# A change to a kernel

A Trainium2 kernel in raw Bass. Each change is traced through the code before it is run; then its result is given, and at the end why.

## The inputs

From the reference program:

~~~python
D_MODEL = 1024
BATCH = 1
SEQ = 1024
DEPTH = 2
DEC_BATCH = 8
DEC_SEQ = 8
PAST_LEN = 1024
PAGE_SIZE = 128
HEAD_DIM = 64
N_EVEN = (DEPTH + 1) // 2
N_ODD = DEPTH // 2
NSA_HEADS = 8
NSA_KV = 2
NSA_REP = NSA_HEADS // NSA_KV
CMP_STRIDE = 16
CMP_BLOCK = 2 * CMP_STRIDE
CMP_HIDDEN = 2 * HEAD_DIM
SEL_BLOCK = 64
N_SELECT = 16
WINDOW = 512
Q_BLOCK = 128
ROPE_DIM = HEAD_DIM // 4
ROPE_THETA = 500000.0
RWKV_HEADS = 8
RWKV_WIDTH = RWKV_HEADS * HEAD_DIM
LORA_W = 64
LORA_A = 64
LORA_G = 128
RWKV_GN_EPS = 64e-5
GLA_HEADS = 4
GLA_DK = D_MODEL // 2 // GLA_HEADS
GLA_DV = D_MODEL // GLA_HEADS
GLA_RANK = 16
GLA_TAU = 16.0
GLA_CHUNK = 64
D_FF = ((8 * D_MODEL // 3 + 255) // 256) * 256
NSA_Q = NSA_HEADS * HEAD_DIM
NSA_KVW = 3 * 2 * NSA_KV * HEAD_DIM
NSA_IN = NSA_Q + NSA_KVW + 3 * NSA_HEADS
RWKV_IN = 3 * RWKV_WIDTH + LORA_W + LORA_A + LORA_G
EVEN_IN = NSA_IN + RWKV_IN
MIX_WIDTH = NSA_Q + RWKV_WIDTH
GLA_KW = GLA_HEADS * GLA_DK
GLA_VW = GLA_HEADS * GLA_DV
~~~

The reference program's inputs, by name, type and shape:

~~~text
x_prompt: float32 [1, 1024, 1024]
x_sample: float32 [8, 8, 1024]
cache_nsa_kv: float32 [1, 80, 128, 4, 2, 64]
cache_nsa_win: float32 [1, 8, 512, 2, 2, 64]
state_rwkv: float32 [1, 8, 8, 64, 64]
state_rwkv_shift: float32 [1, 8, 1792]
state_gla: float32 [1, 8, 4, 128, 256]
page_table: int32 [8, 8]
norm_mix: float32 [2, 1024]
norm_ffn: float32 [2, 1024]
w_in_even: float32 [1, 1024, 3096]
nsa_qnorm: float32 [1, 64]
nsa_knorm: float32 [1, 3, 64]
cmp_w1: float32 [1, 2, 32, 64, 128]
cmp_w2: float32 [1, 2, 128, 64]
cmp_pe: float32 [1, 2, 32, 64]
rwkv_mu: float32 [1, 1792]
rwkv_w0: float32 [1, 512]
rwkv_wB: float32 [1, 64, 512]
rwkv_a0: float32 [1, 512]
rwkv_aB: float32 [1, 64, 512]
rwkv_gB: float32 [1, 128, 512]
rwkv_kk: float32 [1, 512]
rwkv_ka: float32 [1, 512]
rwkv_rk: float32 [1, 8, 64]
rwkv_ln_w: float32 [1, 512]
rwkv_ln_b: float32 [1, 512]
w_out_even: float32 [1, 1024, 1024]
w_in_odd: float32 [1, 1024, 3088]
gla_gate_up: float32 [1, 16, 512]
gla_gate_b: float32 [1, 512]
gla_norm: float32 [1, 256]
w_out_odd: float32 [1, 1024, 1024]
ffn_gate: float32 [2, 1024, 2816]
ffn_up: float32 [2, 1024, 2816]
ffn_down: float32 [2, 2816, 1024]
~~~

## The kernel

This version passes the check below. Parts that the changes do not touch are left out, as marked.

~~~python
from contextlib import ExitStack
import numpy as np
import concourse.bass as bass
from concourse import mybir
F32 = mybir.dt.float32
F32R = mybir.dt.float32r
I32 = mybir.dt.int32
BF16 = mybir.dt.bfloat16
ALU = mybir.AluOpType
ACT = mybir.ActivationFunctionType
AX = mybir.AxisListType.X
ds = bass.ds
# ... lines 13 to 38 left out
        "ones": np.ones((P, P)),
        "upto": (c64 >= t64) * 1.0,
        "upto8": (c64 >= t64) * same8 * 1.0,
        "bcol": np.broadcast_to((np.arange(8)[:, None] == c64[0][None, :] // 8) * 1.0, (P, 8, 64)),
        "brow": (t64 // 8 == np.arange(8)[None, :]) * 1.0,
        "scan": np.broadcast_to(np.where(np.arange(TOK) < NP, np.arange(TOK) % 64, np.arange(TOK) % 8)[None, :] != 0, (P, TOK)) * 1.0,
        "blk": (i[:, None] // 64 == i[None, :] // 64) * 1.0,
        "causal": np.where(i[None, :] <= i[:, None], 0.0, NEG),
        "window": np.where(i[None, :] > i[:, None], 0.0, NEG),
        "cmpmask": np.where(16 * np.arange(NCMP)[None, None, :] + 31 <= (i[:, None] + 128 * np.arange(8)[None, :])[:, :, None], 0.0, NEG),
        "seen": (i[:, None] >= 31) * 1.0,
        "id2": (t64 == c64) * 1.0,
        "below": (c64 < t64) * 1.0,
        "above": (c64 > t64) * 1.0,
        "below8": (c64 < t64) * same8 * 1.0,
        "above8": (c64 > t64) * same8 * 1.0,
        "smask": np.where(np.arange(8)[None, :] <= i[:, None] % 8, 0.0, NEG),
        "swmask": np.where(np.arange(8)[None, :] > i[:, None] % 8, 0.0, NEG),
        "selmap": ((16 * i[:, None] <= 64 * np.arange(NSEL)[None, :] + 63) & (16 * i[:, None] + 31 >= 64 * np.arange(NSEL)[None, :]) & (i[:, None] < NCMP)) * 1.0,
        "samerow": ((i[:, None] // 32 == i[None, :] // 32) & (i[:, None] % 8 == i[None, :] % 8)) * 1.0,
        "blkid": np.broadcast_to(np.arange(NSEL)[None, :] * 1.0, (P, NSEL)),
    }
    half = 8
    inv = (np.float32(500000.0) ** (-np.arange(half, dtype=np.float32) / np.float32(half))).astype(np.float32)
    pos = np.concatenate([np.arange(NP), 1024 + np.arange(NS) % SS, np.zeros(64)]).astype(np.float32)
    ang = pos[:, None] * inv[None, :]
    rope = np.concatenate([np.cos(ang), np.sin(ang)], axis=1).reshape(9, P, 16).transpose(1, 0, 2)
    parts["rope"] = rope
    return {k: np.ascontiguousarray(v, dtype=np.float32) for k, v in parts.items()}
GLA_CONST = ("ident", "ones", "upto", "upto8", "bcol", "brow", "scan")
PARAMS = (("mix", 16), ("ffn", 16), ("mu", 14), ("w0", 4), ("a0", 4), ("kk", 4), ("ka", 4), ("rk", 4),
          ("lnw", 4), ("lnb", 4), ("gb", 4), ("gn", 2), ("eps", 1), ("gneps", 1))
def names(**items):
    return type("Names", (), items)()
def spare_products(pe, out, left, right, n):
    for _ in range(n):
        pe.matmul(out, left, right, start=True, stop=True)
class Counted:
    def __init__(self, sem):
        self.sem = sem
        self.waited = {}
    def mark(self, instruction):
        instruction.then_inc(self.sem, 1)
    def next(self, engine, n=1):
        who = str(engine.engine)
        self.waited[who] = self.waited.get(who, 0) + n
        engine.wait_ge(self.sem, self.waited[who])
class Signal(Counted):
    def __init__(self, nc, ctx, name):
        Counted.__init__(self, ctx.enter_context(nc.semaphore(name)))
def signals(nc, ctx, prefix, listed):
    return names(**{n: Signal(nc, ctx, prefix + n) for n in listed.split()})
def allocate(nc, ctx):
    sb = lambda name, shape: ctx.enter_context(nc.sbuf_tensor(name, shape, F32))
    sem = lambda n: ctx.enter_context(nc.semaphore(n))
    param = sb("param", [P, sum(n for _, n in PARAMS)])
    col, at = {}, 0
    for name, n in PARAMS:
        col[name] = param[:, at:at + n]
        at += n
    with ExitStack() as whole:
        resid = whole.enter_context(nc.sbuf_tensor("resid", [P, KT, TOK], F32))
    low = ctx.enter_context(nc.sbuf_tensor("resid_low", [P, KT, TOK], F32R))
    g = names(nc=nc, param=param, col=col, resid=resid, resid_low=low, mean=sb("mean", [P, P]))
# ... lines 103 to 108 stand in the diff
    g.out_sems = names(**{n: sem("wo_" + n) for n in ("here0", "here1")})
    g.ps = ctx.enter_context(nc.psum_tensor("ps", [P, 8, 512], F32))
    return g
def allocate_mixer(g, ctx, shapes):
    sb = lambda name, shape: ctx.enter_context(g.nc.sbuf_tensor(name, shape, F32))
    layer = g.layer
    const = sb(f"const{layer}", [P, sum(int(np.prod(s[1:])) for s in shapes.values())])
    items, at = {}, 0
    for name, s in shapes.items():
        n = int(np.prod(s[1:]))
        v = const[:, at:at + n]
        items[name] = v.rearrange("p (a b) -> p a b", b=s[2]) if len(s) == 3 else v
        at += n
    with ExitStack() as whole:
        act = whole.enter_context(g.nc.sbuf_tensor(f"act{layer}", [P, KT, TOK], F32))
    act_high = None
    if layer == 0:
        ctx.enter_context(g.nc.sbuf_tensor("act_place", [P, KT, TOK], F32))
    else:
        act_high = ctx.enter_context(g.nc.sbuf_tensor("act_high", [P, KT, TOK], F32R))
    m = names(nc=g.nc, next_sum=g.next_sum, next_square=g.next_square, const=const, resid_low=g.resid_low, resid_stored=g.resid_stored, spilled=g.spilled, out_here=(g.out_sems.here0, g.out_sems.here1), col=g.col, resid=g.resid, mean=g.mean, ps=g.ps, norm_signals=g.norm_signals,
              const_here=g.const_here, acts_here=g.acts_here, x_here=g.x_here, param_here=g.param_here, layer=layer, act=act, act_high=act_high, shapes=shapes, **items)
    return m
def load_inputs(g, d):
    nc = g.nc
    with nc.Block() as block:
        @block.sync
        def _(sp):
            for c, (o, n) in enumerate(CH):
                sp.dma_start(g.resid[:, :, o:o + n], d.x[:, :, o:o + n]).then_inc(g.x_here[c], 16)
                if c == 0:
                    sp.dma_start(g.param[:, :], d.param).then_inc(g.param_here, 16)
        @block.gpsimd
        def _(pool):
            pool.memset(g.mean[:, :], 1.0 / D)
HALF = TOK // 2
CHUNK = HALF // 2
OUT_ORDER = (0, 4, 1, 5, 2, 6, 3, 7)
PAIRS = FT // 2
SUBS = ((0, 4), (4, 4), (8, 3))
ZONES = ((0, 1, 2, 3), (0, 1, 2, 3), (0, 2, 3))
UNITS = 2 * PAIRS + 4 * len(SUBS)
DOWN_ORDER = ((1, 3, 2, 0), (0, 1, 2, 3), (0, 1, 2, 3))
PARKED = (0, 4, 1, 5, 6, 7)
A_BANK, B_BANK, D_BANK, C_BANK = 0, 2, 4, 6
MEAN_BANKS = (2, 3, 4)
# ... lines 155 to 161 stand in the diff
    return names(**one, **{n: [sem(f"{n}{i}") for i in range(m)] for n, m in FF_ROWS.items()})
def clear_signals(pool, ids):
    for i in ids:
        if i - 1 not in ids:
            pool.sem_clear(range(i, next(z for z in range(i, 257) if z not in ids)))
def output_and_feed_forward(g, layer, act_in, waiting, held, w_out, gain, w_gate, w_up, w_down, hid, const_size, resid_from, resid_to, win_to, win_from):
    nc = g.nc
    name = f"ff{layer}_"
    so, norm, ps = g.out_sems, g.norm_signals, g.ps
    with ExitStack() as ctx:
        def at(n, offset, shape, dt=F32):
            with ExitStack() as own:
                if offset:
                    own.enter_context(nc.sbuf_tensor(f"{name}{n}_before", [P, offset], F32))
                return own.enter_context(nc.sbuf_tensor(name + n, shape, dt))
        if layer == 0:
            o = const_size + KT * TOK
            g.next_sum, g.next_square = at("next_sum", o, [P, TOK]), at("next_square", o + TOK, [P, TOK])
            other_square = at("other_square", o - TOK, [P, TOK])
            assert o - TOK >= 14 * HALF and o + 2 * TOK <= 28 * HALF
        zone = 14 * HALF
        sets = [at(f"sets{i}", 2 * zone * i, [P, 2, 2, 7, HALF], F32R) for i in range(2)]
        sets_raw = [at(f"sets_raw{i}", 2 * zone * i, [P, 2, 2, 7, HALF], F32) for i in range(2)]
        places = [2 * zone + TOK * i for i in range(2 * KT)]
        for_high, for_low = places[0:4] + places[7:11], places[11:16] + places[4:7]
        ah = [at(f"mix_high{k}", for_high[k], [P, TOK], F32R) for k in range(KT)]
        al = [at(f"mix_low{k}", for_low[k], [P, TOK], F32R) for k in range(KT)]
        sums = at("sums", 4 * zone, [P, 4, 4, P])
        o = 2 * zone + 2 * KT * TOK
        raw = at("raw", o, [P, 2, KT, P])
        o += 2 * KT * P
        qh = [at(f"quarter_high{f}", o + 2 * KT * P * f, [P, KT // (f + 1), P], F32R) for f in range(2)]
        ql = [at(f"quarter_low{f}", o + (KT * P, 5 * KT * P // 2)[f], [P, KT // (f + 1), P], F32R) for f in range(2)]
        o += 3 * KT * P
        sh, sl = at("sum_high", o, [P, 4, 4, P], F32R), at("sum_low", o + 16 * P, [P, 4, 4, P], F32R)
        wh = [at(f"wh{i}", o + 2 * KT * P * i, [P, KT, P], F32R) for i in range(2)]
        wl, w = ([at(f"{n}{i}", o + 2 * KT * P * i + KT * P, [P, KT, P], dt) for i in range(2)] for n, dt in (("wl", F32R), ("w", F32)))
        o += 4 * KT * P
        sqsum, sq_rest = at("sqsum", o, [P, TOK]), at("sq_rest", o + TOK, [P, NS])
        early_rest, early_diff = at("early_rest", o + TOK + NS, [P, HALF]), at("early_diff", o + TOK + NS + HALF, [P, HALF])
        last_square = sums[:, :, :, :].rearrange("p a k m -> p (a k m)")[:, 0:TOK]
        rs = sqsum
        gates, ups, turned = g.resid[:, 0:2, :], g.resid[:, 4:6, :], g.resid[:, 6:8, :]
        turned, last_turned = (x.rearrange("p a (b n) -> p (a b) n", b=2) for x in (turned, gates))
        turned_of = lambda i: last_turned if i == PAIRS - 1 else turned
        part = lambda x, a, z, v, s: x[a // 2][:, a % 2:a % 2 + z - a, v, s, :]
        set_raw = lambda j, s: sets_raw[j // 2][:, j % 2, 1, s, :]
        set_of = lambda j, v, s: sets[j // 2][:, j % 2, v, s, :]
        quarter = lambda x, i: x[:, i // 2, HALF * (i % 2):HALF * (i % 2) + HALF]
        half = lambda t, i: g.resid[:, t, HALF * i:HALF * i + HALF]
        first_sums = [quarter(gates, i)[:, 0:4 * P].rearrange("p (k m) -> p k m", k=4) for i in (0, 2, 1, 3)]
        sum_of = lambda n, i: (sums[:, i, 0:len(zones(n)), :] if n else first_sums[i])
        in_banks = lambda x: x.rearrange("p (c n) -> p c n", c=2)
        from_bank = lambda bank: ps[:, bank:bank + 2, 0:CHUNK]
        fs = g.ff_sems
        early, high, both = (Counted(x) for x in (fs.early, fs.high, fs.both))
# ... lines 218 to 224 stand in the diff
        scaled, silu_done = fs.scaled, fs.silu_done
        hid_done, hid_turned, hid_stored, turn_stored = fs.hid_done, fs.hid_turned, fs.hid_stored, fs.turn_stored
        parked, back, resid_here = fs.parked, fs.back, fs.resid_here
        loaded = lambda i: held[i] if layer == 1 and i < 2 else w[i % 2]
        here = (so.here0, so.here1)
        first_ready, third_ready = (1, 3, 5, 7), (2, 4, 6, 8)
        def kind(n):
            return ("gate", "up")[n % 2] if n < 2 * PAIRS else "down"
        def sub(n):
            return (n - 2 * PAIRS) // 4
        def zones(n):
            return range(4) if kind(n) != "down" else ZONES[sub(n)]
        def down_pair(n):
            return DOWN_ORDER[sub(n)][(n - 2 * PAIRS) % 4]
        def opens(n):
            return 2 * PAIRS <= n < UNITS and (n - 2 * PAIRS) % 4 == 0
        def half_of(n, x, i):
            k = len(zones(n))
            return x[:, i:2 * k:2, :] if kind(n) == "down" else x[:, k * i:k * i + k, :]
        def block_sum(j, s):
            if j == 2:
                return early_rest[:, :] if s == 6 else quarter(ups, s - 2)
            return early_diff[:, :] if (j, s) == (3, 4) else set_raw(j, s)
        def direct(n, f):
            x = raw[:, f, 0:2 * len(zones(n)), :]
            return x if f == 0 else half_of(n, raw[:, f, :, :], 1)
# ... lines 251 to 256 stand in the diff
                sp.dma_start(w[i % 2][:, :, :], w_out[OUT_ORDER[i]]).then_inc(here[i % 2], 16)
            def load_resid(q):
                for t in OUT_ORDER[2 * q:2 * q + 2]:
                    sp.dma_start(g.resid[:, t, :], resid_from[:, t, :]).then_inc(resid_here[q], 16)
            def park(i):
                t = OUT_ORDER[i]
# ... lines 263 to 279 stand in the diff
                sp.dma_start(hid[i, 6], ups[:, 1, HALF:TOK]).then_inc(hid_stored, 16)
            def store_turned(i):
                sp.wait_ge(hid_turned, i + 1)
                sp.dma_start(hid[i, 2:6].rearrange("s p n -> p s n"), turned_of(i)).then_inc(turn_stored, 16)
            def load_set(p, s):
                first, k = SUBS[p]
                sp.wait_ge(prod, 7 * (2 * PAIRS + 4 * p - 1) + s + 1)
                if s == 0:
                    sp.wait_ge(hid_stored, 32 * (first + k))
                    sp.wait_ge(turn_stored, 16 * (first + k))
                for x, (a, z) in enumerate(zone_parts(p)):
                    i = first + (a if p < 2 else x)
                    sp.dma_start(part(sets_raw, a, z, 1, s), hid[i:i + z - a, s].rearrange("j p n -> p j n")).then_inc(set_here[s], 16)
            def bring_back(q):
                t = 2 * DOWN_ORDER[0][q]
                sp.dma_start(g.resid[:, t:t + 2, :], g.parked[:, t:t + 2, :]).then_inc(back[q], 16)
            if layer == 0:
                load_out(0)
                for k in range(4, KT):
                    sp.dma_start(act_in[:, k, :], waiting[:, k - 4, :]).then_inc(g.acts_here[k], 16)
                    if k == 5:
# ... lines 301 to 307 stand in the diff
                sp.wait_ge(done, i - 1)
                load_out(i)
                park(i - 2)
# ... lines 311 to 318 stand in the diff
                if 2 <= n < 2 * PAIRS and kind(n - 1) == "up" or n == 2 * PAIRS + 1:
                    store_hidden(n // 2 - 1)
                if n >= 2 and kind(n) == "gate":
                    store_turned(n // 2 - 1)
                if n == 2 * PAIRS + 2:
                    sp.wait_ge(hid_turned, PAIRS)
                    sp.wait_ge(hid_stored, 32 * PAIRS)
                    bring_back(2)
                    store_turned(PAIRS - 1)
                if n == 2 * PAIRS + 3:
                    sp.wait_ge(turn_stored, 16 * PAIRS)
                    bring_back(3)
                if opens(n + 1):
                    for s in range(7):
                        load_set(sub(n + 1), s)
                if layer == 0 and 1 <= n <= NB:
                    sp.dma_start(win_to[n - 1], win_from[n - 1, 8:512, :]).then_inc(g.window_copied, 16)
            for n in range(UNITS - 4, UNITS):
                for f, ready in ((1, out_a3), (0, out_c2)):
                    t = 2 * down_pair(n) + f
                    sp.wait_ge(ready, n + 1)
                    sp.dma_start(resid_to[:, t, :], g.resid[:, t, :]).then_inc(g.resid_stored, 16)
        @block.gpsimd
        def _(pool):
            def low_out(i):
                pool.wait_ge(hi, i + 1)
                k = 2 if i == 0 else 0
                if k:
                    early.mark(pool.tensor_tensor(wl[0][:, 0:k, :], loaded(0)[:, 0:k, :], wh[0][:, 0:k, :].bitcast(F32), ALU.subtract))
# ... lines 348 to 355 stand in the diff
                for x, (u, v) in enumerate(((wh, ah), (wl, ah), (wh, al))):
                    for c, (o, m) in enumerate(CH):
                        mm = pe.matmul(ps[:, 3 * (i % 2) + c, 0:m], u[i % 2][:, k, :], v[k][:, o:o + m],
                                       start=(k == 0 and x == 0), stop=(k == KT - 1 and x == 2))
                return mm
            def product(n, q, bank, left_high, left_low, first=True, of=None):
                of = range(len(zones(n))) if of is None else of
                if opens(n):
                    pe.wait_ge(set_low[q], 4 + sub(n) + 1)
                for j in of:
                    z = zones(n)[j]
                    if n == 0:
                        pe.wait_ge(set_low[q], j + 1)
                    for x, (u, v) in enumerate(((left_high, 0), (left_low, 0), (left_high, 1))):
                        for c in range(2):
                            mm = pe.matmul(ps[:, bank + c, 0:CHUNK], u[:, j, :], set_of(z, v, q)[:, CHUNK * c:CHUNK * c + CHUNK],
                                           start=(first and j == 0 and x == 0), stop=(j == len(zones(n)) - 1 and x == 2), skip_group_check=True)
                if j == len(zones(n)) - 1:
                    mm.then_inc(prod, 1)
            def squares_summed():
                pe.wait_ge(sq_added, KT - 1)
                pe.wait_ge(out_b, 1)
                pe.wait_ge(out_d, 1)
                for bank, (o, m) in zip(MEAN_BANKS, CH):
                    pe.matmul(ps[:, bank, 0:m], g.mean[:, :], sqsum[:, o:o + m], start=True, stop=True).then_inc(norm.mean_ready.sem, 1)
            spare_products(pe, ps[:, 7, 0:256], g.mean[:, :], act_in[:, 7 * layer, 0:256], 5)
            for i in range(KT):
                if i == 0:
                    early.next(pe)
                else:
                    pe.wait_ge(lo, i + 1)
                if i >= 2:
                    pe.wait_ge(out, i - 1)
                for k in range(KT):
                    if i == 0:
                        both.next(pe)
                        if k == 2:
                            pe.wait_ge(lo, 1)
                    mm = output_products(i, k)
                mm.then_inc(done, 1)
            for n in range(UNITS):
                k = len(zones(n))
                a11, a12 = ((half_of(n, qh[0], i), half_of(n, ql[0], i)) for i in range(2))
                a22 = (qh[1], ql[1])
                pe.wait_ge(quarter_low[0], n + 1)
                if n == 0:
                    pe.wait_ge(out, KT - 1)
                    product(n, 0, A_BANK, *a11, of=(0, 1))
                    pe.wait_ge(out, KT)
                    product(n, 1, B_BANK, *a12, of=(0, 1))
                    pe.wait_ge(quarter_low[1], 1)
                    product(n, 2, D_BANK, *a22, of=(0, 1))
                    product(n, 0, A_BANK, *a11, of=(2, 3))
                    product(n, 1, B_BANK, *a12, of=(2, 3))
                    product(n, 2, D_BANK, *a22, of=(2, 3))
                else:
                    pe.wait_ge(out_a3, n)
                    product(n, 0, A_BANK, *a11)
                    pe.wait_ge(out_b, n)
                    if n == 1:
                        pe.wait_ge(norm.root_ready.sem, 3 * g.norms + 3)
                    product(n, 1, B_BANK, *a12)
                    pe.wait_ge(quarter_low[1], n + 1)
                    pe.wait_ge(out_d, n)
# ... lines 420 to 438 left out
        def _(act):
            def high_out(i):
                act.wait_ge(here[i % 2], 16 * (layer * KT // 2 + i // 2 + 1))
# ... lines 442 to 459 left out
            def opening(j, s):
                if s < 2:
                    t = j + 4 * s
                    act.activation(set_of(j, 0, s), half(t, 0), ACT.Copy, scale=gain[:, t:t + 1]).then_inc(set_high[s], 1)
# ... lines 464 to 467 left out
                act.activation(set_of(j, 0, s), block_sum(j, s), ACT.Copy, scale=scale).then_inc(set_high[s], 1)
            def next_set(p, s):
                act.wait_ge(set_here[s], 32 * (p + 1))
                for a, z in zone_parts(p):
                    act.activation(part(sets, a, z, 0, s), part(sets_raw, a, z, 1, s), ACT.Copy).then_inc(set_high[s], 1)
            def high_quarters(n, f):
                act.wait_ge(raw_here[f], 16 * (n + 1))
# ... lines 475 to 477 left out
                act.activation(qh[f][:, 0:x.shape[1], :], x, ACT.Copy).then_inc(quarter_high[f], 1)
            def high_sum(n, i):
                act.wait_ge(summed, n + 1)
# ... lines 481 to 483 left out
            def moved(n, q, bank, i, signal):
                if kind(n) != "down":
# ... lines 486 to 488 left out
                    to = quarter(gates if kind(n) == "gate" else ups, i)
# ... lines 490 to 503 left out
            def freed(n):
                if n == 0:
                    act.wait_ge(parked[0], 64)
                elif kind(n) == "gate":
# ... lines 508 to 511 left out
            begun = 3 if layer == 0 else 2
            for k in range(begun):
                if layer == 1:
# ... lines 515 to 517 left out
            for k in range(begun, KT):
                if layer == 0 and k >= 4:
                    act.wait_ge(g.acts_here[k], 16)
                if layer == 1 and k < 6:
# ... lines 522 to 578 left out
            for n in range(1, UNITS):
                high_sum(n, 3)
                if opens(n):
                    next_set(sub(n), 4)
# ... lines 583 to 587 left out
                if layer == 0 and n > UNITS - 4:
                    next_square(2 * (n - UNITS + 3), out_c2, n - 1)
                if opens(n):
                    next_set(sub(n), 5)
                if n + 1 < UNITS:
                    high_quarters(n + 1, 0)
                moved(n, 2, D_BANK, 2, out_d)
                if opens(n):
                    next_set(sub(n), 6)
                if n + 1 < UNITS:
                    high_quarters(n + 1, 1)
                if layer == 0 and n > UNITS - 4:
                    next_square(2 * (n - UNITS + 3) + 1, out_c2, n - 1)
                if opens(n + 1):
                    next_set(sub(n + 1), 0)
                moved(n, 3, A_BANK, 1, out_a2)
                if n + 1 < UNITS:
                    high_sum(n + 1, 0)
                if opens(n + 1):
                    next_set(sub(n + 1), 1)
                moved(n, 4, C_BANK, 3, out_c1)
                if n + 1 < UNITS:
                    high_sum(n + 1, 1)
                    if opens(n + 1):
                        next_set(sub(n + 1), 2)
                    high_sum(n + 1, 2)
                    if opens(n + 1):
                        next_set(sub(n + 1), 3)
            if layer == 0:
                next_square(7, out_a3, UNITS - 1)
                next_square(6, out_c2, UNITS - 1)
        @block.vector
        def _(dve):
            def subtract(to, x, y):
                return dve.tensor_tensor(to, x, y, ALU.subtract)
            def fold(i):
                dve.wait_ge(resid_here[i // 2], 32)
# ... lines 625 to 651 left out
            def opening(j, s):
                dve.wait_ge(set_high[s], j + 1)
# ... lines 654 to 660 left out
                m.then_inc(set_low[s], 1)
            def next_set(p, s):
                for x, (a, z) in enumerate(zone_parts(p)):
                    dve.wait_ge(set_high[s], 4 + 2 * p + x + 1)
                    m = subtract(part(sets, a, z, 1, s), part(sets_raw, a, z, 1, s), part(sets, a, z, 0, s).bitcast(F32))
                m.then_inc(set_low[s], 1)
            def quarter_sums(n):
                for f in range(2):
                    dve.wait_ge(raw_here[f], 16 * (n + 1))
                a11, a12, a21, a22 = (half_of(n, raw[:, f, :, :], i) for f in range(2) for i in range(2))
# ... lines 671 to 677 left out
                dve.tensor_tensor(to[3], a12, to[0], ALU.add).then_inc(summed, 1)
            def low_quarters(n, f):
                x = direct(n, f)
                k = x.shape[1]
                dve.wait_ge(quarter_high[f], n + 1)
                subtract(ql[f][:, 0:k, :], x, qh[f][:, 0:k, :].bitcast(F32)).then_inc(quarter_low[f], 1)
# ... lines 684 to 687 left out
            def block_of(n, i):
                if kind(n) == "down":
                    return half(2 * down_pair(n) + i // 2, i % 2)
                return quarter(gates if kind(n) == "gate" else ups, i)
# ... lines 692 to 695 left out
            def finish(n):
# ... lines 697 to 699 left out
                if kind(n) == "down" or n == 2 * PAIRS - 1:
# ... lines 701 to 706 left out
            def scale(n):
                dve.drain()
                for f in range(2):
                    if kind(n) == "gate":
# ... lines 711 to 713 left out
            def first_added(n):
                if sub(n) == 0 and n > 2 * PAIRS:
                    dve.wait_ge(back[n - 2 * PAIRS], 16)
                dve.drain()
                added(n, 0, A_BANK, 0).then_inc(out_a1, 1)
            def turn(i):
                turned = turned_of(i)
                if i == 0:
                    dve.wait_ge(parked[1], 32)
# ... lines 723 to 734 left out
            for k in range(KT):
                high.next(dve)
                if layer == 1 and k == 5:
                    dve.wait_ge(lo, 2)
                both.mark(subtract(al[k][:, :], act_in[:, k, :], ah[k][:, :].bitcast(F32)))
            for i in range(KT):
# ... lines 741 to 752 left out
                if i == 5:
                    dve.wait_ge(parked[0], 64)
# ... lines 755 to 798 left out
            for n in range(1, UNITS):
                down = kind(n) == "down"
                low_sum(n, 3)
                finish(n - 1)
                if opens(n):
                    next_set(sub(n), 3)
                if down:
                    first_added(n)
                if opens(n):
                    next_set(sub(n), 4)
                elif n + 1 < UNITS and n != 2 * PAIRS + 1:
# ... lines 810 to 813 left out
                if layer == 0 and n > UNITS - 4:
                    norm.next_squared.next(dve)
                    if n > UNITS - 3:
# ... lines 817 to 821 left out
                if kind(n) == "gate" and n >= 2:
# ... lines 823 to 826 left out
                elif n + 1 < UNITS and not opens(n):
                    low_quarters(n + 1, 0)
                if down:
                    added(n, 2, D_BANK, 2).then_inc(out_d, 1)
                if opens(n):
                    next_set(sub(n), 5)
                elif n + 1 < UNITS and not late:
                    low_quarters(n + 1, 1)
                if down:
# ... lines 836 to 840 left out
                if n + 1 < UNITS and not opens(n):
                    low_sum(n + 1, 0)
                if opens(n + 1):
                    next_set(sub(n + 1), 0)
                if down:
                    added(n, 4, C_BANK, 3).then_inc(out_c1, 1)
                if opens(n):
                    next_set(sub(n), 6)
                    low_quarters(n + 1, 0)
                    low_quarters(n + 1, 1)
                elif n + 1 < UNITS:
                    low_sum(n + 1, 1)
                if opens(n + 1):
                    next_set(sub(n + 1), 1)
                if layer == 0 and n > UNITS - 4:
# ... lines 856 to 868 left out
                if n + 1 < UNITS:
                    low_sum(n + 1, 2)
                    if opens(n + 1):
                        next_set(sub(n + 1), 2)
            finish(UNITS - 1)
            if layer == 0:
                norm.next_squared.next(dve)
                sum_next(other_square)
def nsa_project(g, d, rw, c):
# ... lines 878 to 884 left out
    with ExitStack() as ctx:
        sem = lambda s: ctx.enter_context(nc.semaphore("np_" + s))
# ... lines 887 to 895 left out
        rw_mean, rw_centered, rw_var, rw_root, rw_gate, rw_gated = (sem("rw_" + n) for n in ("mean", "centered", "var", "root", "gate", "gated"))
        product, squared, summed, root, scaled = sem("product"), sem("squared"), sem("summed"), sem("root"), sem("scaled")
# ... lines 898 to 973 left out
        def _(act):
# ... lines 975 to 982 left out
            for t, R in tiles:
                b = 3 * (t % 2)
                act.wait_ge(product, t + 1)
                if t >= 1:
                    act.wait_ge(summed, t)
# ... lines 988 to 991 left out
                act.wait_ge(summed, t + 1)
# ... lines 993 to 1002 left out
        def _(dve):
# ... lines 1004 to 1025 left out
            for t, R in tiles:
# ... lines 1027 to 1032 left out
                dve.tensor_reduce(rn[0:R, 1, :], sq[0:R, :].rearrange("p (h c) -> p h c", c=HD), AX, ALU.add).then_inc(summed, 1)
# ... lines 1034 to 1060 left out
    sem = lambda s: ctx.enter_context(nc.semaphore("nc_" + s))
# ... lines 1062 to 1071 left out
def compress_pages(d, c, eng, s, of, here):
    for b in (2 * of, 2 * of + 1):
        for i in range(8):
            at = (4 * (s % 2) + b) * 8 + i
            page = eng.value_load(c.pt[0:1, at:at + 1], min_val=0, max_val=79)
            eng.dma_start(c.past[s % 2][:, 2 * b:2 * b + 2, i * 64:(i + 1) * 64],
# ... lines 1078 to 1082 left out
        sem = lambda s: ctx.enter_context(nc.semaphore("nc_" + s))
# ... lines 1084 to 1221 left out
def sample_buffers(g, ctx):
# ... lines 1223 to 1230 left out
    g.gate = sb("gate", [P, 4, 3])
# ... lines 1232 to 1246 left out
def nsa_prompt(g, d):
# ... lines 1248 to 1261 left out
        at = 448 if y < short else 768
# ... lines 1263 to 1269 left out
    with ExitStack() as ctx:
        sem = lambda s: ctx.enter_context(nc.semaphore("na_" + s))
# ... lines 1272 to 1282 left out
        masks_ready, blank, summed, stored = sem("masks_ready"), sem("blank"), sem("summed"), sem("stored")
# ... lines 1284 to 1287 left out
        def _(sp):
# ... lines 1289 to 1295 left out
            for i in range(4):
                for b2 in range(2):
                    for h in range(8):
                        r0 = 64 * b2 + 8 * h
                        sp.dma_start(g.gate[r0:r0 + 8, i, :], d.gate_rows[(2 * i + b2) * 8:(2 * i + b2) * 8 + 8, 3 * h:3 * h + 3])\
# ... lines 1301 to 1309 left out
        def _(pe):
# ... lines 1311 to 1356 left out
            def values(y):
# ... lines 1358 to 1370 left out
                mm.then_inc(summed, 1)
# ... lines 1372 to 1392 left out
        def _(act):
# ... lines 1394 to 1406 left out
            def move(x):
# ... lines 1408 to 1410 left out
                if y >= 2:
                    act.wait_ge(summed, y - 1)
# ... lines 1413 to 1440 left out
        def _(dve):
# ... lines 1442 to 1452 left out
            def weights(y, gr):
# ... lines 1454 to 1456 left out
                gate = lambda c: g.gates[:, t, 3 * (4 * gr + r) + c:3 * (4 * gr + r) + c + 1]
# ... lines 1458 to 1461 left out
                m = dve.tensor_scalar(x[:, 0:n], x[:, 0:n], weight[:, i % 4, 0:1], gate(1 + part), ALU.mult, ALU.mult)
                if part == 1:
                    c = x[:, 640:640 + NCMP]
                    m = dve.tensor_scalar(c, c, weight[:, i % 4, 1:2], gate(0), ALU.mult, ALU.mult)
                m.then_inc(scaled, 1)
            def store(t):
                dve.wait_ge(summed, 8 * t + 8)
# ... lines 1469 to 1495 left out
def nsa_sample(g, d):
    nc = g.nc
    with ExitStack() as ctx:
        sem = lambda s: ctx.enter_context(nc.semaphore("ns_" + s))
# ... lines 1500 to 1502 left out
        newv, gate = g.newv, g.gate
# ... lines 1504 to 1522 left out
        turned, moved, summed, mixed, o_turned, o_out = (sem(s) for s in ("turned", "moved", "summed", "mixed", "o_turned", "o_out"))
        block = ctx.enter_context(nc.Block())
        @block.sync
        def _(sp):
            load_past(g, d, sp, 4)
            sp.wait_ge(summed, 1)
            load_past(g, d, sp, 6)
        @block.gpsimd
        def _(pool):
            pool.wait_ge(queries, 1)
            load_past(g, d, pool, 5)
            pool.wait_ge(summed, 1)
            load_past(g, d, pool, 7)
        @block.tensor
        def _(pe):
# ... lines 1538 to 1594 left out
            def values_rest(i):
# ... lines 1596 to 1602 left out
                mm.then_inc(summed, 1)
# ... lines 1604 to 1656 left out
        def _(dve):
# ... lines 1658 to 1709 left out
            def sums(i):
# ... lines 1711 to 1717 left out
                dve.tensor_tensor(weight[:, 0:2], weight[:, 0:2], gate[:, i, 1:3], ALU.mult)
            def mix(i):
                dve.wait_ge(summed, i + 1)
# ... lines 1721 to 1725 left out
                dve.scalar_tensor_tensor(o[:, :], g.ps[:, 6, 0:64], gate[:, i, 0:1], o[:, :], ALU.mult, ALU.add).then_inc(mixed, 1)
# ... lines 1727 to 1746 left out
def rwkv_mix(g, d, late):
    nc = g.nc
    with ExitStack() as ctx:
# ... lines 1750 to 1753 left out
        with ExitStack() as first:
            sq = first.enter_context(nc.sbuf_tensor("rw_norm_sq", [P, 2, KT, 384], F32))
            rs = first.enter_context(nc.sbuf_tensor("rw_norm_rs", [P, 3, 384], F32))
# ... lines 1757 to 1759 left out
        b = names(
# ... lines 1761 to 1768 left out
            raw=[sb("raw", [P, TOK])[:, :], idle[:, 2, :]],
# ... lines 1770 to 1781 left out
        h = signals(nc, ctx, "rh_", "scored masked tokens powers wg_ready wg_out u_ready u_out y_ready y_out s_ready s_out m8_s "
                    "lowered mixed squared rooted logged summed decayed factored spared bonus_in centered scaled shifted")
        w_here = [ctx.enter_context(nc.semaphore("rw_w_here0")), ctx.enter_context(nc.semaphore("rw_w_here1"))]
        small, st_here, stored, y_stored = (ctx.enter_context(nc.semaphore("rw_" + n)) for n in ("small", "st_here", "stored", "y_stored"))
# ... lines 1786 to 1801 left out
def rwkv_features(g, d, b, s, w_here, small, st_here, sq, rs):
# ... lines 1803 to 1810 left out
    with nc.Block() as block:
# ... lines 1812 to 1872 left out
        def _(act):
            def raw(x, half):
# ... lines 1875 to 1877 left out
                for p, o, n in ps3(half):
                    a = act.activation(b.raw[x % 2][:, o:o + n], p, ACT.Copy)
# ... lines 1880 to 1892 left out
            raw(LORA, 0)
            act.wait_ge(s.mixed_in.sem, LORA + 1)
            s.lora_ready.mark(act.activation(b.lora[0:64, 0, :], b.lora[0:64, 0, :], ACT.Tanh))
            raw(KEYS, 1)
            raw(RECEPTANCE, 0)
# ... lines 1898 to 1909 left out
            raw(GATE, 0)
# ... lines 1911 to 1916 left out
            raw(VALUES, 1)
        @block.vector
        def _(dve):
            ar = lambda which: b.ar[0][:, :, which, :]
            chunked = lambda x: x.rearrange("p (c t) -> p c t", t=64)
            def mixed(x):
                i = RWKV_FIRST[x]
                out = b.lora[:, i, :] if i < 2 else (b.r[:, :], b.k[:, :], b.v[0])[i - 2]
                y = b.raw[x % 2]
# ... lines 1926 to 1984 left out
def rwkv_heads(g, d, b, s, w_here, st_here, stored, y_stored, filled, taken):
# ... lines 1986 to 1992 left out
    def fills(j):
# ... lines 1994 to 1996 left out
        gate = [] if j == 0 else [(f"gate{c}", 0) for c in range(3)]
        if j == 3:
            return early + later + gate
        tail = [] if j == 2 else [("nz0", 0), ("nz1", 1), ("nz2", 0), ("na0", 1), ("na1", 0), ("na2", 1)]
        return ([("k0", 0)] + early + [("k1", 0), ("k2", 1), ("r0", 0)] + later + [("r1", 1)] + [(f"kk{c}", 0) for c in range(3)]
                + [("r2", 1), ("v0", 0), ("v1", 1)] + gate + [("v2", 1)] + tail + [("bonus0", 0), ("bonus1", 1), ("bonus2", 0)])
    place, count = {}, [0, 0]
# ... lines 2004 to 2008 left out
    mixed, squared, rooted, logged, summed, decayed = s.mixed, s.squared, s.rooted, s.logged, s.summed, s.decayed
    factored, spared, bonus_in, centered, scaled, shifted = s.factored, s.spared, s.bonus_in, s.centered, s.scaled, s.shifted
    def full(eng, j, name):
        x, n = place[j, name]
        eng.wait_ge(filled[x], n + 1)
    def free(eng, j, name):
        x, n = place[j, name]
        if n:
            eng.wait_ge(taken[x], n)
    def consumed(eng, j, name):
        x, n = place[j, name]
        eng.wait_ge(taken[x], n + 1)
# ... lines 2021 to 2030 left out
    with nc.Block() as block:
        @block.sync
        def _(sp):
            for j in range(4):
# ... lines 2035 to 2039 left out
                if j >= 1:
                    for c in range(3):
                        consumed(sp, j, f"gate{c}")
# ... lines 2043 to 2061 left out
        def _(pe):
# ... lines 2063 to 2202 left out
            def gate(j, c):
                single(j, f"gate{c}", b.lw[:, 1, P * (j - 1):P * j], b.lora[:, 1, :])
# ... lines 2205 to 2221 left out
            def beside(j, x):
                if j == 3:
# ... lines 2224 to 2227 left out
                    elif 24 <= x <= 26:
                        gate(j, x - 24)
# ... lines 2230 to 2296 left out
                if 24 <= x <= 26 and j >= 1:
                    gate(j, x - 24)
# ... lines 2299 to 2348 left out
        def _(act):
# ... lines 2350 to 2364 left out
            def raw(j, what, c):
# ... lines 2366 to 2371 left out
                took(j, name, act.activation(b.raw[n % 2][:, o:o + m], g.ps[:, bank(j, name), 0:m], ACT.Copy))
# ... lines 2373 to 2382 left out
            def decay(j, x):
                if x == 0:
                    summed.next(act)
# ... lines 2386 to 2392 left out
            def beside(j, x):
# ... lines 2394 to 2416 left out
                if x in (3, 7, 9):
                    raw(j, "k", (3, 7, 9).index(x))
# ... lines 2419 to 2424 left out
                if x in (13, 16, 20):
                    raw(j, "r", (13, 16, 20).index(x))
# ... lines 2427 to 2430 left out
                if x in (22, 25, 29):
                    raw(j, "v", (22, 25, 29).index(x))
# ... lines 2433 to 2476 left out
        def _(dve):
# ... lines 2478 to 2538 left out
            def mix(j, what, step):
                n = 3 * j + "krv".index(what)
                tile = RWKV_USES[5 + n]
                x, out = b.raw[n % 2], (b.k[:, :], b.r[:, :], b.v[(j + 1) % 2])["krv".index(what)]
# ... lines 2543 to 2555 left out
            def beside(j, x):
# ... lines 2557 to 2559 left out
                if j >= 1:
# ... lines 2561 to 2582 left out
                    if 25 <= x <= 27:
                        dve.drain()
                        t, ps = from_bank(j, f"gate{x - 25}")
                        took(j, f"gate{x - 25}", dve.tensor_tensor(y[:, t], y[:, t], ps, ALU.mult))
                if j == 3:
                    return
                if j == 0:
# ... lines 2590 to 2592 left out
                    if x == 8:
                        dve.drain()
                        summed.mark(dve.tensor_tensor(b.lw_[:, :], b.cum[:, :], b.lw_[:, :], ALU.subtract))
# ... lines 2596 to 2638 left out
                if j < 2:
# ... lines 2640 to 2642 left out
                    if x == 35:
                        dve.drain()
                        summed.mark(dve.tensor_tensor(b.lw_[:, :], b.cum[:, :], b.lw_[:, :], ALU.subtract))
# ... lines 2646 to 2676 left out
def gla_mix(g, d, const_size):
    nc = g.nc
    with ExitStack() as ctx:
        sb = lambda s, shape, dt=F32: ctx.enter_context(nc.sbuf_tensor("gl_" + s, shape, dt))
        two = lambda s, shape: [sb(f"{s}{i}", shape) for i in range(2)]
        sem = lambda s: ctx.enter_context(nc.semaphore("gl_" + s))
        here_size = sum(int(np.prod(g.shapes[n][1:])) for n in g.shapes)
        with ExitStack() as first:
            first.enter_context(nc.sbuf_tensor("gl_norm_before", [P, const_size - here_size + 2 * TOK + 16], F32))
            rs = first.enter_context(nc.sbuf_tensor("gl_norm_rs", [P, 3, 384], F32))
        square, root, ref, dec = sb("square", [P, 9]), sb("root", [P, 9]), sb("ref", [P, 2, 24]), two("dec", [P, 24])
        junk, up = sb("junk", [P, 256]), sb("up", [P, 512])
        raw0, at, kt = sb("raw0", [P, 9, 256]), sb("at", [P, 9, 64]), sb("kt", [P, 9, P])
        shared = sb("shared", [P, TOK])
        states = sb("shifted", [P, 3, TOK])
        b = names(
# ... lines 2693 to 2698 left out
            v=sb("v", [P, 9, 256]), raw=[raw0, sb("raw1", [P, 9, 256])],
            junk=junk, square=square, root=root, ref=ref, dec=dec, at=at, kt=kt,
            st=sb("st", [P, 4, 256]), st8=sb("st8", [P, NB, 256]), gate=sb("gate", [P, 2, TOK]))
# ... lines 2702 to 2707 left out
def gla_heads(g, d, b, s, signal, here, first_here, small, st_here, st_stored, st8_stored, o_stored, rs):
# ... lines 2709 to 2713 left out
    first = "G0 K0 Q0 G1 L0 K1 G2 L1 L2 K2 Q1 Q2 V0 V1 V2 V3 V4 V5 V6 V7 V8 F0 F1 F2 F3 F4 F5 F6 F7 F8"
# ... lines 2715 to 2718 left out
    def sequence(h):
        listed = (first if h < 0 else middle if h < 3 else fourth if h == 3 else last).split()
# ... lines 2721 to 2733 left out
    def full(eng, h, x):
        eng.wait_ge(s.filled, place[h, x][0] + 1)
    def consumed(eng, h, x):
        eng.wait_ge(s.taken_d if by_vector(x) else s.taken_a, place[h, x][1])
    def free(eng, h, x):
        n = place[h, x][0]
        if n >= 4:
            consumed(eng, *order[n - 4])
    def outer_bank(h, t):
        return 2 if h == 3 and t == 9 else 0
    def gate_of(h, y):
        return (b.q, b.k)[y][:, :] if h == 3 else b.gate[:, y, :]
# ... lines 2746 to 2758 left out
        name, to = units[u], b.stage[u % 2]
# ... lines 2760 to 2768 left out
    def used(eng, u):
        name = units[u]
        n = int(name[1]) if len(name) > 1 else 4
        if name == "G":
            full(eng, -1, "G2")
        elif name[0] in "KQ":
            full(eng, n - 1, name[0] + "2")
        elif name[0] in "AB":
            full(eng, n - 1, "V8")
        else:
            full(eng, n - 1, "R2" if name[0] == "R" else "R5")
# ... lines 2780 to 2786 left out
    with nc.Block() as block:
        @block.sync
        def _(sp):
# ... lines 2790 to 2795 left out
            for h in phases:
                q = h - 1
                if 0 <= q < 3:
                    consumed(sp, h, "N4")
                    sp.dma_start(d.gla_out[:, 2 * q:2 * q + 2, :], b.gate[:, :, :]).then_inc(o_stored, 16)
# ... lines 2801 to 2852 left out
        def _(pe):
# ... lines 2854 to 2932 left out
            for h in phases:
                n, q = h + 1, h - 1
                for x in sequence(h):
# ... lines 2936 to 2940 left out
                    if kind == "N":
                        raw = b.raw[q % 2]
                        pe.wait_ge(scaled.sem, 3 * q + (3 if t == 4 else 1 + t % 2))
                        free(pe, h, x)
                        if t < 4:
                            for r in range(4):
                                mm = pe.transpose(out[:, r * P:r * P + P], raw[:, 4 * (t % 2) + r, P * (t // 2):P * (t // 2) + P], g.ident)
                        else:
                            for y in range(2):
                                mm = pe.transpose(out[:, NS * y:NS * y + NS], raw[0:NS, 8, P * y:P * y + P], g.ident[0:NS, 0:NS])
# ... lines 2951 to 2979 left out
        def _(act):
            def took(a):
                a.then_inc(s.taken_a, 1)
            def out(h, t):
# ... lines 2984 to 2988 left out
                o_out.mark(act.activation(b.raw[h % 2][0:R, t, :], ps, ACT.Copy))
# ... lines 2990 to 3074 left out
        def _(dve):
# ... lines 3076 to 3100 left out
            def scale(q):
                raw = b.raw[q % 2]
# ... lines 3103 to 3106 left out
                for y in range(2):
                    part = raw[:, 4 * y:4 * y + 4, :]
                    scaled.mark(dve.tensor_tensor(part, part, b.root[:, 4 * y:4 * y + 4].unsqueeze(2).to_broadcast([P, 4, 256]), ALU.mult))
                scaled.mark(dve.tensor_scalar(raw[0:NS, 8, :], raw[0:NS, 8, :], b.root[0:NS, 8:9], None, ALU.mult))
            def gated(h, t):
# ... lines 3112 to 3116 left out
                to = b.gate if q < 3 else g.act[:, 6:8, :]
# ... lines 3118 to 3202 left out
def program(nc, d, shapes):
    const_size = sum(int(np.prod(v[1:])) for v in shapes.values())
    with ExitStack() as ctx:
        g = allocate(nc, ctx)
        g.spilled = nc.dram_tensor("spilled_tokens", (P, KT, TOK), F32, kind="Internal").ap()
        g.parked = nc.dram_tensor("parked_tokens", (P, KT, TOK), F32, kind="Internal").ap()
        hid = nc.dram_tensor("hidden_sets", (PAIRS, 7, P, HALF), F32, kind="Internal").ap()
        load_inputs(g, d)
        for layer in range(2):
            g.layer = layer
            with ExitStack() as mixer:
                m = allocate_mixer(g, mixer, shapes if layer == 0 else {n: shapes[n] for n in GLA_CONST})
                m.norms = 2 * layer
                held = None
                if layer == 0:
# ... lines 3218 to 3230 left out
            if layer == 0:
# ... lines 3232 to 3234 left out
            g.norms = 2 * layer + 1
            output_and_feed_forward(g, layer, m.act, d.rwkv_out, held, (d.w_out_even, d.w_out_odd)[layer],
                                    g.col["ffn"][:, KT * layer:KT * layer + KT], d.wg[layer], d.wu[layer], d.wd[layer], hid, const_size, (d.x, g.spilled)[layer], (g.spilled, d.y)[layer], d.win_rows, d.cache_win_rows)
# ... lines 3238 to 3321 left out
~~~

## The check

Each version is built for the chip and then run in the instruction-level simulator with its race detector on. The run must end, and the outputs must be finite and agree with the reference within bounds. A version can fail by a data race, a semaphore race, a deadlock, NaN or inf, wrong values, a read of memory that it has not written, or a refusal by the build. The simulator fills memory that was never written with NaN and refuses most reads of bytes that still belong to an earlier tile.

## Change 1, to the kernel above

~~~diff
--- before.py
+++ after.py
@@ -103,6 +103,7 @@
     g.next_sum = g.next_square = None
     g.norm_signals = signals(nc, ctx, "norm_", "squares mean_ready root_ready next_squared next_summed normed")
     g.const_here = sem("const_here")
+    g.raw_here = [[sem(f"raw_here{layer}{f}") for f in range(2)] for layer in range(2)]
     g.window_copied, g.resid_stored = sem("window_copied"), sem("resid_stored")
     g.acts_here = [sem(f"acts_here{i}") for i in range(KT)]
     g.x_here, g.param_here = [sem(f"x_here{c}") for c in range(3)], sem("param_here")
@@ -155,7 +156,7 @@
 FF_SEMS = "early high both " \
           "hi lo done out squared sq_added rest_ready sums_ready summed sum_high sum_low prod " \
           "out_a1 out_b out_d out_a2 out_c1 out_a3 out_c2 scaled silu_done hid_done hid_turned hid_stored turn_stored"
-FF_ROWS = dict(set_high=7, set_low=7, set_here=7, raw_here=2, quarter_high=2, quarter_low=2, parked=2, back=4, resid_here=4)
+FF_ROWS = dict(set_high=7, set_low=7, set_here=7, quarter_high=2, quarter_low=2, parked=2, back=4, resid_here=4)
 def feed_forward_signals(nc, ctx):
     sem = lambda n: ctx.enter_context(nc.semaphore("ff_" + n))
     one = {n: sem(n) for n in FF_SEMS.split()}
@@ -218,7 +219,7 @@
         hi, lo, done, out = fs.hi, fs.lo, fs.done, fs.out
         squared, sq_added, rest_ready, sums_ready = fs.squared, fs.sq_added, fs.rest_ready, fs.sums_ready
         set_high, set_low, set_here = fs.set_high, fs.set_low, fs.set_here
-        raw_here, quarter_high, quarter_low = fs.raw_here, fs.quarter_high, fs.quarter_low
+        raw_here, quarter_high, quarter_low = g.raw_here[layer], fs.quarter_high, fs.quarter_low
         summed, sum_high, sum_low, prod = fs.summed, fs.sum_high, fs.sum_low, fs.prod
         out_a1, out_b, out_d, out_a2 = fs.out_a1, fs.out_b, fs.out_d, fs.out_a2
         out_c1, out_a3, out_c2 = fs.out_c1, fs.out_a3, fs.out_c2
@@ -251,6 +252,17 @@
         def zone_parts(p):
             return ((0, 2), (2, 4)) if p < 2 else ((0, 1), (2, 4))
         block = ctx.enter_context(nc.Block())
+        def load(eng, n):
+            if n >= 1:
+                eng.wait_ge(summed, n)
+            for f in range(2):
+                if n >= 1:
+                    eng.wait_ge(quarter_low[f], n)
+                if kind(n) == "down":
+                    first, k = SUBS[sub(n)]
+                    eng.dma_start(raw[:, f, 0:2 * k, :], w_down[2 * down_pair(n) + f, :, 2 * first:2 * first + 2 * k, :]).then_inc(raw_here[f], 16)
+                else:
+                    eng.dma_start(raw[:, f, :, :], (w_gate if kind(n) == "gate" else w_up)[2 * (n // 2) + f]).then_inc(raw_here[f], 16)
         @block.sync
         def _(sp):
             def load_out(i):
@@ -263,17 +275,6 @@
                 if t in PARKED:
                     sp.wait_ge(out, i + 1)
                     sp.dma_start(g.parked[:, t, :], g.resid[:, t, :]).then_inc(parked[t >= 6], 16)
-            def load(n):
-                if n >= 1:
-                    sp.wait_ge(summed, n)
-                for f in range(2):
-                    if n >= 1:
-                        sp.wait_ge(quarter_low[f], n)
-                    if kind(n) == "down":
-                        first, k = SUBS[sub(n)]
-                        sp.dma_start(raw[:, f, 0:2 * k, :], w_down[2 * down_pair(n) + f, :, 2 * first:2 * first + 2 * k, :]).then_inc(raw_here[f], 16)
-                    else:
-                        sp.dma_start(raw[:, f, :, :], (w_gate if kind(n) == "gate" else w_up)[2 * (n // 2) + f]).then_inc(raw_here[f], 16)
             def store_hidden(i):
                 sp.wait_ge(hid_done, 2 * i + 2)
                 sp.dma_start(hid[i, 0:2].rearrange("s p n -> p s n"), ups[:, :, 0:HALF]).then_inc(hid_stored, 16)
@@ -301,7 +302,6 @@
                         load_out(1)
             load_resid(0)
             load_resid(1)
-            load(0)
             load_resid(2)
             load_resid(3)
             for i in range(2, KT):
@@ -311,8 +311,6 @@
             park(KT - 2)
             park(KT - 1)
             for n in range(UNITS):
-                if n + 1 < UNITS:
-                    load(n + 1)
                 if n == 2 * PAIRS:
                     sp.wait_ge(turn_stored, 16 * (PAIRS - 1))
                     bring_back(1)
@@ -348,8 +346,11 @@
                 pool.tensor_tensor(wl[i % 2][:, k:KT, :], loaded(i)[:, k:KT, :], wh[i % 2][:, k:KT, :].bitcast(F32), ALU.subtract).then_inc(lo, 1)
             if layer == 0:
                 clear_signals(pool, sorted(nc.free_semaphores))
+            load(pool, 0)
             for i in range(KT):
                 low_out(i)
+            for n in range(1, UNITS):
+                load(pool, n)
         @block.tensor
         def _(pe):
             def output_products(i, k):
~~~

### Trace

1. The hunks in order.
 - `allocate`: adds `g.raw_here`, four semaphores `raw_here00`, `raw_here01`, `raw_here10`, `raw_here11`, held for the whole program.
 - `FF_ROWS`: drops `raw_here=2`, so one feed-forward set goes from 65 to 63 semaphores.
 - Local name: `raw_here` is now `g.raw_here[layer]`.
 - `load(eng, n)` moves to function level with the same waits, the same DMAs and the target `raw[:, f, ...]`.
 - The old `load(n)` leaves the sync block.
 - `load(0)` leaves the sync stream, and `load(n + 1)` leaves its unit loop.
 - The pool stream gains `load(pool, 0)` before the `low_out` loop and `load(pool, n)` for n = 1..33 after it.

2. Semaphore supply. The listed names give 28 singles, and the rows gave 7+7+7+2+2+2+2+4+4 = 37, so 65 before and 63 now. The global part goes from 6+1+2+8+3+1+2 = 23 to 27. With one feed-forward set alive the growth is 2. With a separate set per layer, both alive, it is 0. Whether the rest comes near the limit rests on the left-out allocations and on how `g.ff_sems` is made; no total can be formed. The growth is small.

3. Clearing. Can `clear_signals(pool, sorted(nc.free_semaphores))` erase a load's increments? `g.raw_here` is entered in the outer `ctx` and never released, so its ids are not in the free list. The clear also stands before `load(pool, 0)` on pool. Layer 1 uses its own pair, which starts at zero whatever layer 0 counted, so `wait_ge(raw_here[f], 16 * (n + 1))` starts from the right base in both layers. The Trainium skill's DMA page asks for one dedicated semaphore that is 0 at first use, and this holds.

4. Names and shapes. `load` uses `kind`, `sub`, `SUBS`, `down_pair`, `raw`, `summed` and `quarter_low`, all bound before the blocks run. No `load(n)` call remains in the printed sync code. Units: D_FF = 2816, PAIRS = 11, UNITS = 22 + 12 = 34. Before: load(0), then n+1 for n = 0..32, so 0..33. Now: 0 and 1..33. The counts agree: the last wait is 16*34 = 544 per f, and 34 loads give 544.

5. Legality on gpsimd. The DMA runs from DRAM to SBUF with no transpose, and the matching sync DMA had no cast. `raw` is F32, 128 partitions, at most 4 KiB contiguous per partition and f. The down case takes `2*first:2*first+2*k`, a contiguous run of 8 or 6 blocks. Per the skill's DMA page, GpSimd DMAs are the software path and post 16 increments, so multiples of 16 still count whole transfers. A DVE two-port mode can delay descriptors, which costs only time.

6. First load's place. `raw` starts at 2*zone + 2*KT*TOK = 15232 + 17408 = 32640 floats and ends at 34688. `sums` ends at 30464 + 2048 = 32512, the `places` tiles end at 32640, and the quarters start at 34688, so no feed-forward buffer shares its bytes. Did sync perform a wait before the old `load(0)` that protected an older tenant? Its predecessors were `load_out(0)`, the `act_in` loads, `load_out(1)`, `load_resid(0)` and `load_resid(1)`; none waits in the printed lines. Issuing from pool therefore removes no printed protection.

7. Reuse of `raw`. For n = 1 pool waits `summed` >= 1, then `quarter_low[f]` >= 1. `summed` follows the DVE's last sum of unit 0, whose operands come from both `raw` halves. The ACT read in `high_quarters(0, f)` raises `quarter_high[f]`; DVE waits for it in `low_quarters(0, f)`, which reads `raw` and raises `quarter_low[f]`. So load(1) overwrites half f only after both engines read it. At n = 22 the waits are 22, and at n = 33 they are 33; the chain is identical. The shared counters close this.

8. Can a `raw_here` wait be met by a wrong increment? The wait for 16*(n+1) could be polluted only if load(n+1) were in flight. Load(n+1) needs `quarter_low[f]` >= n+1 and `summed` >= n+1, which come after both readers' waits for load n. At most one transfer per f is in flight, so no mixing.

9. Deadlock on pool. Load(0) waits for nothing. `low_out(i)` waits `hi` >= i+1 and is followed by load(1). Does anything before `low_out(7)` need load(1)? Formerly sync reached load(1) only after `park(KT-1)`. `OUT_ORDER[7]` is 7, which is in `PARKED`, so that park waited `out` >= 8. `out` 8 needs all output products, and the last needs `lo` >= 8. So everything through `low_out(7)` already finished without load(1). Afterwards pool waits only on `summed` and `quarter_low`, raised by DVE from earlier loads, with no cycle.

10. Sync lost the waits on `summed` and `quarter_low` before each unit's work. Which access leaned on them? `store_hidden(i)` keeps `hid_done` >= 2i+2 and `store_turned(i)` keeps `hid_turned` >= i+1. `bring_back(1)` writes tiles 6 and 7 and keeps `turn_stored` >= 160; store_turned(0..9) gives exactly 160. `bring_back(2)` writes `ups` and keeps `hid_turned` >= 11 and `hid_stored` >= 352. `bring_back(3)` writes `gates` and keeps `turn_stored` >= 176. The DRAM source tiles 6 and 7 are ordered too: `turn(0)` waits `parked[1]` >= 32 before any turned store. Tiles 0, 1, 4 and 5 are covered by the four completions of `parked[0]` >= 64. These close without the removed waits.

11. `load_set` needs more care. At n = 21 it waits `prod` >= 7*21 + 1 = 148 for p = 0, s = 0, then `hid_stored` >= 128 and `turn_stored` >= 64, while up to 320 and 160 may be issued. Could later stores fill a missing early one? `prod` 148 means unit 21's first product, after `pe.wait_ge(out_a3, 21)`, so earlier units were moved. Reuse of `ups` by later pairs must already have waited for the early stores; the exact ACT lines are left out, but that chain passes through product and move signals, not through sync's removed load waits. p = 1 and p = 2 come after `hid_stored` >= 352 and `turn_stored` >= 176, so 256/128 and 352/176 are already settled.

12. WAR on the sets: for each s the destination is last read by PE product s, and `prod` >= 148+s covers it. ACT and DVE readers come before it through `set_high`, `set_low` and PE's wait. At n = 25 the threshold is 7*25 + s + 1, and at n = 29 it is 7*29 + s + 1. The removed waits added nothing for these bytes.

13. Window copies may start earlier but move other DRAM rows, from `d.cache_win_rows` at 8:512 to `d.win_rows`, and count on `window_copied`. Final residual stores keep `out_a3` and `out_c2` at n+1. The two queues' DMAs may interleave, but no pair shares bytes without a wait.

14. Weighing. The riskiest new access is pool's load(n) overwriting `raw`, closed by `eng.wait_ge(summed, n)` together with `eng.wait_ge(quarter_low[f], n)`. The next risk is sync running ahead into `load_set`, closed by its `prod` wait. What remains uncertain is the semaphore budget and the left-out layer handover. No fault follows from the printed lines, so the forecast is that the kernel passes.

Verdict before the run: it passes the check (chance of passing: 81 in 100).

### Result

The version passed the check. It also gave the right result on a Trainium2 chip.

## Why change 1 passed

A near version failed with a semaphore race:

~~~text
SemaphoreRace: Pool (I-40756) drains, which waits for semaphore $215 ff_raw_here0 to reach 1088, the software DGE's count for the DMAs it queued on it, but the semaphore is at 544 after being decremented or cleared without a dma_reset: on hardware Pool is still waiting (dma_reset the semaphore before clearing it).
~~~

From that version to this one:

~~~diff
--- before.py
+++ after.py
@@ -104,4 +104,5 @@
     g.norm_signals = signals(nc, ctx, "norm_", "squares mean_ready root_ready next_squared next_summed normed")
     g.const_here = sem("const_here")
+    g.raw_here = [[sem(f"raw_here{layer}{f}") for f in range(2)] for layer in range(2)]
     g.window_copied, g.resid_stored = sem("window_copied"), sem("resid_stored")
     g.acts_here = [sem(f"acts_here{i}") for i in range(KT)]
@@ -156,5 +157,5 @@
           "hi lo done out squared sq_added rest_ready sums_ready summed sum_high sum_low prod " \
           "out_a1 out_b out_d out_a2 out_c1 out_a3 out_c2 scaled silu_done hid_done hid_turned hid_stored turn_stored"
-FF_ROWS = dict(set_high=7, set_low=7, set_here=7, raw_here=2, quarter_high=2, quarter_low=2, parked=2, back=4, resid_here=4)
+FF_ROWS = dict(set_high=7, set_low=7, set_here=7, quarter_high=2, quarter_low=2, parked=2, back=4, resid_here=4)
 def feed_forward_signals(nc, ctx):
     sem = lambda n: ctx.enter_context(nc.semaphore("ff_" + n))
@@ -219,5 +220,5 @@
         squared, sq_added, rest_ready, sums_ready = fs.squared, fs.sq_added, fs.rest_ready, fs.sums_ready
         set_high, set_low, set_here = fs.set_high, fs.set_low, fs.set_here
-        raw_here, quarter_high, quarter_low = fs.raw_here, fs.quarter_high, fs.quarter_low
+        raw_here, quarter_high, quarter_low = g.raw_here[layer], fs.quarter_high, fs.quarter_low
         summed, sum_high, sum_low, prod = fs.summed, fs.sum_high, fs.sum_low, fs.prod
         out_a1, out_b, out_d, out_a2 = fs.out_a1, fs.out_b, fs.out_d, fs.out_a2
~~~

The riskiest point is the move of `load` to Pool, which puts its DMAs on the software DGE. The message states the deciding rule: the DGE keeps its own count of increments queued on a semaphore, and Pool's drain waits for that count, so clearing without a `dma_reset` strands it when Pool queues loads on the semaphore again after the clear, as layer 1 does there.

Each layer makes 34 loads per `f`: 34 × 16 = 544, and two layers make 1088. In the near version `raw_here` came from `fs.raw_here`, shared by both layers. The message finds `ff_raw_here0` at 544 against 1088, so it was cleared between the layers; that clear likely stands in left-out lines.

Here `g.raw_here = [[sem(f"raw_here{layer}{f}") for f in range(2)] for layer in range(2)]` allocates in the outer stack of `allocate`. `raw_here=2` leaves `FF_ROWS`, and `g.raw_here[layer]` picks a fresh pair. With the run clean, semaphore and DGE count both end at 544 in each layer. Separate pairs also suit the waits, which restart at `16 * (n + 1)`: one uncleared pair would already hold 544 in layer 1 and let its readers through early (from the code, not run). The DMA page's rule, a dedicated semaphore that is 0 at first DMA use, supports the pair.

The trace in hindsight. The forecast was right. Step 3 decided it: it asked whether a clear could erase the loads' increments and closed that with the outer `ctx` and "its own pair". It did not know that the software DGE keeps a count which a clear leaves behind, and step 14 ranked the overwrite of `raw` as riskiest instead. Recounted and right: 65 and 63 semaphores, 23 and 27 global ones, 34 loads, 544, `raw` from 32640 to 34688, `prod` 148, `hid_stored` 352. Step 2 (semaphore budget) and step 11 (reuse of `ups`) rested on left-out lines. The clean build, simulator run and chip result settle the budget; the simulator run met no race in the handover or the stores, and the chip gave the right result.

To carry over. When DMA issue moves from the sync queue to Pool, check whether each completion semaphore is cleared or reused later: the software DGE's own count survives a clear without `dma_reset`. If the waits restart from zero per phase, check that the semaphore is 0 when each phase begins: a fresh one is, and for Pool's DMAs so is one given a `dma_reset` before it is cleared.
